# A change to a kernel

A Trainium2 kernel in Tile for eight cores. Each change is traced through the code before it is run; then its result is given, and at the end why.

## The inputs

From the reference program:

~~~python
D_MODEL = 1024
BATCH = 1
SEQ = 1024
DEPTH = 1
N_MIXERS = 3
NORM_EPS = 1e-6
POOL_WINDOWS = (2, 4, 8, 16)
POOL_GROUPS = len(POOL_WINDOWS)
POOL_CH = D_MODEL // POOL_GROUPS
SCONV_WIDTH = 3
SSM_EXPAND = 2
SSM_D_INNER = SSM_EXPAND * D_MODEL
SSM_HEAD_DIM = 64
SSM_HEADS = SSM_D_INNER // SSM_HEAD_DIM
SSM_GROUPS = 4
SSM_STATE = 128
SSM_CONV_WIDTH = 4
SSM_CHUNK = 128
SSM_CONV_DIM = SSM_D_INNER + 2 * SSM_GROUPS * SSM_STATE
SSM_IN_DIM = SSM_D_INNER + SSM_CONV_DIM + SSM_HEADS
MOE_GROUPS = 4
MOE_EXPERTS_PER_GROUP = 8
MOE_EXPERTS = MOE_GROUPS * MOE_EXPERTS_PER_GROUP
MOE_TOP_K = 2
MOE_D_FF = 512
MOE_BLOCK = 128
N_POOL_LAYERS = len(range(0, DEPTH, N_MIXERS))
N_SCONV_LAYERS = len(range(1, DEPTH, N_MIXERS))
N_SSM_LAYERS = len(range(2, DEPTH, N_MIXERS))
kernel_name = "hybrid_pool_conv_ssd_hmoe"
~~~

The reference program's inputs, by name, type and shape, before any split over the cores:

~~~text
x: bfloat16 [1, 1024, 1024]
norm_mix: bfloat16 [1, 1024]
norm_ffn: bfloat16 [1, 1024]
norm_final: bfloat16 [1024]
pool_w: bfloat16 [1, 4, 256, 256]
pool_scale: bfloat16 [1, 1024]
sconv_in_w: bfloat16 [0, 1024, 3072]
sconv_taps: bfloat16 [0, 3, 1024]
sconv_out_w: bfloat16 [0, 1024, 1024]
ssm_in_w: bfloat16 [0, 1024, 5152]
ssm_conv_w: bfloat16 [0, 4, 3072]
ssm_conv_b: bfloat16 [0, 3072]
ssm_dt_bias: bfloat16 [0, 32]
ssm_a_log: bfloat16 [0, 32]
ssm_d: bfloat16 [0, 32]
ssm_norm_w: bfloat16 [0, 2048]
ssm_out_w: bfloat16 [0, 2048, 1024]
router_group_w: bfloat16 [1, 1024, 4]
router_group_b: bfloat16 [1, 4]
router_expert_w: bfloat16 [1, 1024, 32]
router_expert_b: bfloat16 [1, 32]
expert_w_gu: bfloat16 [1, 32, 1024, 1024]
expert_w_down: bfloat16 [1, 32, 512, 1024]
~~~

## The kernel

This version passes the check below.

~~~python
import numpy as np
from concourse import mybir
import concourse.bass as bass
from concourse.libnrt import CoreAddress, get_dma_mask_from_physical, logical_to_physical_core_id
BF = mybir.dt.bfloat16
F16 = mybir.dt.float16
F32 = mybir.dt.float32
I32 = mybir.dt.int32
AF = mybir.ActivationFunctionType
OP = mybir.AluOpType
AX = mybir.AxisListType
ALL = [list(range(8))]
EPS = 1e-6
WINDOWS = (2, 4, 8, 16)
CAP = 48
NT = 3
COLS = ((0, 384), (384, 384), (768, 256))
FW = 1032
def input_shard_spec():
    return {}
def pool_tables():
    tab = np.zeros((8, 144, 4, 128), np.float32)
    for core in range(8):
        for g, win in enumerate(WINDOWS):
            for t in range(128):
                pos = core * 128 + t
                cnt = min(pos + 1, win)
                for s in range(t - win + 1, t + 1):
                    if pos - t + s < 0:
                        continue
                    tab[core, s if s >= 0 else 128 + 16 + s, g, t] += 1.0 / cnt
                tab[core, t, g, t] -= 1.0
    return tab.reshape(8, 144, 512)
def half_tables():
    p = np.arange(128)
    ident = np.eye(128)
    tri = (p[:, None] <= p[None, :]).astype(np.float64)
    iota = np.broadcast_to(p[None, :] + 1, (128, 128))
    block = (p[:, None] // 16 == np.arange(32)[None, :] // 4).astype(np.float64)
    return np.concatenate([ident, tri, iota, block], 1).astype(np.float16)
def kernel(tc, ins, outs):
    nc = tc.nc
    V, S, G, T, Y = nc.vector, nc.scalar, nc.gpsimd, nc.tensor, nc.sync
    x_in, wgu_in, wdn_in = ins["x"], ins["expert_w_gu"], ins["expert_w_down"]
    ptab = nc.inline_tensor(pool_tables(), name="ptab")
    htab = nc.inline_tensor(half_tables(), name="htab")
    with (
        tc.sbuf_pool(name="sb", bufs=1) as sb,
        tc.sbuf_pool(name="sb2", bufs=2) as sb2,
        tc.psum_pool(name="ps", bufs=4) as ps,
    ):
        turn = [0]
        def bank(tag=None):
            turn[0] += 1
            t = ps.tile([128, 512], F32, name="acc", tag=tag or ("pa", "pb")[turn[0] % 2])
            return t
        def small(name, shape, dt=F32, tag=None):
            return sb.tile([128] + shape, dt, name=name, tag=tag or name)
        xh, ones, phr = small("xh", [1024], BF), small("ones", [128], BF), small("phr", [2, 512], BF)
        V.memset(xh[:], 0.0)
        V.memset(ones[:], 1.0)
        V.memset(phr[:], 0.0)
        eps = small("eps", [1])
        V.memset(eps[:], EPS)
        nhalf, zero = small("nhalf", [1]), small("zero", [512], BF)
        xhT = small("xhT", [8, 128], BF)
        hc, wr = small("hc", [416], F16), small("wr", [8, 36], BF)
        S.dma_start(out=hc[:], in_=htab[:, :])
        ident, tri, iota = hc[:, 0:128], hc[:, 128:256], hc[:, 256:384]
        block = hc[:, 384:416]
        S.dma_start(out=wr[:, :, 4:36], in_=ins["router_expert_w"][0].rearrange("(o p) e -> p o e", p=128))
        S.dma_start(out=wr[:, :, 0:4], in_=ins["router_group_w"][0].rearrange("(o p) e -> p o e", p=128))
        vt = sb.tile([24, 128], BF, name="vt")
        for k, nm in enumerate(("norm_mix", "pool_scale", "norm_ffn")):
            G.dma_start(out=vt[8 * k:8 * k + 8, :], in_=ins[nm][0].rearrange("(o p) -> o p", p=128))
        nfr = sb.tile([1, 1024], BF, name="nfr")
        G.dma_start(out=nfr[:], in_=ins["norm_final"].rearrange("(a d) -> a d", a=1))
        G.memset(nhalf[:], -0.5)
        G.memset(xhT[:], 0.0)
        G.memset(zero[:], 0.0)
        x, pw, pm = small("x", [1024], BF), small("pw", [4, 2, 256], BF), small("pm", [512])
        ph = sb.tile([16, 512], F32, name="ph")
        psB, nfinB = small("psB", [1024], BF), small("nfinB", [1024], BF)
        bB = small("bB", [36], BF)
        loads = tc.manual_schedule(engines={mybir.EngineType.SP})
        loads.__enter__()
        pid = Y.partition_id()
        Y.dma_start(out=x[:], in_=x_in[0, bass.ds(pid * 128, 128), :])
        Y.dma_start(out=xh[0:16], in_=x_in[0, bass.ds((pid * 128 + 1008) % 1024, 16), :])
        Y.dma_start(out=pw[:], in_=ins["pool_w"][0].rearrange("g (o p) d -> p g o d", p=128))
        Y.dma_start(out=pm[:], in_=ptab[bass.ds(pid, 1), 0:128, :].rearrange("a p f -> (a p) f"))
        Y.dma_start(out=ph[:], in_=ptab[bass.ds(pid, 1), 128:144, :].rearrange("a p f -> (a p) f"))
        Y.dma_start(out=psB[:], in_=ins["pool_scale"][0:1, :].to_broadcast([128, 1024]))
        Y.dma_start(out=bB[:, 0:4], in_=ins["router_group_b"][0:1, :].to_broadcast([128, 4]))
        Y.dma_start(out=bB[:, 4:36], in_=ins["router_expert_b"][0:1, :].to_broadcast([128, 32]))
        gu = {}
        gu0 = small("gu0", [2, 4, 1024], BF)
        def expert(w, e):
            return w[0, bass.ds(pid * 4 + e, 1)].rearrange("a r c -> (a r) c")
        def load_gu(e, h):
            t = gu0[:, h] if e == 0 else small(f"gu{e}{h}", [4, 1024], BF)
            gu[e, h] = t
            load_part(e, h, 0)
            if e != 2 or h != 0:
                load_part(e, h, 1)
        def load_part(e, h, q):
            Y.dma_start(out=gu[e, h][:, 2 * q:2 * q + 2, :], in_=expert(wgu_in, e).rearrange("(o p) f -> p o f", p=128)
                        [:, 4 * h + 2 * q:4 * h + 2 * q + 2, :])
        load_gu(0, 0)
        load_gu(0, 1)
        load_gu(1, 0)
        load_gu(1, 1)
        load_gu(2, 0)
        loads.__exit__(None, None, None)
        def rstd_of(ssqs, name, n=128):
            ms = small(name + "_ms", [1])
            r = small(name, [1])
            V.tensor_scalar(ms[:n], ssqs[0][:n], 1.0 / 1024, EPS, OP.mult, OP.add)
            for s in ssqs[1:]:
                V.scalar_tensor_tensor(ms[:n], s[:n], 1.0 / 1024, ms[:n], OP.mult, OP.add)
            G.tensor_tensor(r[:n], ms[:n], nhalf[:n], OP.pow)
            return r
        junk, junk2, junkh = small("junk", [512], BF), small("junk2", [512], BF), sb.tile([16, 1024], BF, name="junkh")
        in_order = tc.manual_schedule(engines={mybir.EngineType.PE, mybir.EngineType.DVE, mybir.EngineType.Activation})
        in_order.__enter__()
        warm = bank()
        def keep_busy(n, to=None):
            for _ in range(n):
                T.matmul(warm[:, 0:128] if to is None else to, ones[:], ones[:], start=True, stop=True)
        keep_busy(27)
        ssq1 = [small("ssq1a", [1]), small("ssq1b", [1])]
        ssqh = small("ssqh", [1])
        S.activation(junk[:], x[:, 0:512], AF.Square, accum_out=ssq1[0][:])
        V.scalar_tensor_tensor(junk2[:], x[:, 512:1024], 1.0, x[:, 512:1024], OP.mult, OP.mult, accum_out=ssq1[1][:])
        r1 = rstd_of(ssq1, "r1")
        S.activation(junkh[:], xh[0:16], AF.Square, accum_out=ssqh[0:16])
        xT = small("xT", [8, 128], BF)
        px = [bank(), bank(), bank()]
        for h in range(2):
            for o in range(4):
                c = 512 * h + 128 * o
                T.matmul(px[h][:, 128 * o:128 * o + 128], x[:, c:c + 128], ident, start=True, stop=True)
        for o in range(8):
            T.matmul(px[2][:, 16 * o:16 * o + 16], xh[0:16, 128 * o:128 * o + 128], ident[0:16, 0:16],
                     start=True, stop=True)
        V.tensor_copy(xT[:, 0:4, :].rearrange("p o t -> p (o t)"), px[0][:])
        S.copy(xT[:, 4:8, :].rearrange("p o t -> p (o t)"), px[1][:])
        rh = rstd_of([ssqh], "rh", 16)
        V.tensor_copy(xhT[:, :, 0:16], px[2][:, 0:128].rearrange("p (o t) -> p o t", o=8))
        pwT = small("pwT", [4, 2, 256], BF)
        def transpose_pw(g):
            pt = bank()
            for kd in range(2):
                for kc in range(2):
                    c = 256 * kd + 128 * kc
                    T.matmul(pt[:, c:c + 128], pw[:, g, kc, 128 * kd:128 * kd + 128], ident, start=True, stop=True)
            S.copy(pwT[:, g].rearrange("p k c -> p (k c)"), pt[:])
        transpose_pw(0)
        transpose_pw(1)
        pt = bank()
        T.matmul(pt[:, 0:24], vt[:], ident[0:24, 0:24], start=True, stop=True)
        vec = small("vec", [24])
        V.tensor_copy(vec[:], pt[:, 0:24])
        transpose_pw(2)
        transpose_pw(3)
        pmr = small("pmr", [2, 512], BF)
        V.tensor_scalar(pmr[:, 0], pm[:], r1[:], None, OP.mult)
        V.tensor_scalar(phr[0:16, 0], ph[:], rh[0:16], None, OP.mult)
        def col(k):
            return vec[:, 8 * k:8 * k + 8].unsqueeze(2).to_broadcast([128, 8, 36])
        w1f, wpf, w2f = small("w1f", [8, 36]), small("wpf", [8, 36]), small("w2f", [8, 36])
        w1, wp, w2 = small("w1", [2, 8, 36], BF), small("wp", [2, 8, 36], BF), small("w2", [2, 8, 36], BF)
        def split(src, t):
            V.tensor_copy(t[:, 0], src[:])
            V.tensor_tensor(t[:, 1], src[:], t[:, 0], OP.subtract)
        V.tensor_tensor(w1f[:], wr[:], col(2), OP.mult)
        V.tensor_tensor(wpf[:], w1f[:], col(1), OP.mult)
        split(wpf, wp)
        G.tensor_scalar(pm[:], pm[:], r1[:], None, OP.mult)
        G.tensor_tensor(pmr[:, 1], pm[:], pmr[:, 0], OP.subtract)
        G.tensor_scalar(ph[:], ph[:], rh[0:16], None, OP.mult)
        G.tensor_tensor(phr[0:16, 1], ph[:], phr[0:16, 0], OP.subtract)
        pp_ = [bank(), bank()]
        for h in range(2):
            for o in range(4):
                c, g = 512 * h + 128 * o, 2 * h + o // 2
                T.matmul(pp_[h][:, 128 * o:128 * o + 128], x[:, c:c + 128], pmr[:, 0, 128 * g:128 * g + 128],
                         start=True, stop=False)
                T.matmul(pp_[h][:, 128 * o:128 * o + 128], xh[:, c:c + 128], phr[:, 0, 128 * g:128 * g + 128],
                         start=False, stop=True)
        pTs, pws = small("pTs", [8, 128], BF), small("pws", [8, 256], BF)
        for o in range(8):
            S.mul(pTs[:, o, :], pp_[o // 4][:, 128 * (o % 4):128 * (o % 4) + 128], vec[:, o:o + 1])
        def scaled_pw(h):
            V.tensor_tensor(pws[:, 4 * h:4 * h + 4, :].rearrange("p (g o) d -> p g o d", o=2), pw[:, 2 * h:2 * h + 2],
                            psB[:, 512 * h:512 * h + 512].rearrange("p (g d) -> p g d", g=2).unsqueeze(2)
                            .to_broadcast([128, 2, 2, 256]), OP.mult)
        scaled_pw(0)
        scaled_pw(1)
        pt = bank()
        for o in range(8):
            g, kc = o // 2, o % 2
            for a, kd in ((0, 0), (0, 1), (1, 0), (1, 1)):
                T.matmul(pt[:, 36 * o:36 * o + 36], pwT[:, g, kd, 128 * kc:128 * kc + 128],
                         wp[:, a, 2 * g + kd, :], start=kd + a == 0, stop=kd + a == 2)
        V.tensor_tensor(w2f[:], pt[:, 0:288].rearrange("p (o e) -> p o e", o=8), col(0), OP.mult)
        split(w2f, w2)
        split(w1f, w1)
        x1p = [bank(), bank()]
        ssq2 = [small("ssq2a", [1]), small("ssq2b", [1])]
        def mix(h):
            for g in range(2):
                c = 512 * h + 256 * g
                T.matmul(x1p[h][:, 256 * g:256 * g + 256], ident, x[:, c:c + 256], start=True, stop=False)
                for k in range(2):
                    o = 4 * h + 2 * g + k
                    T.matmul(x1p[h][:, 256 * g:256 * g + 256], pTs[:, o, :], pws[:, o, :], start=False, stop=k == 1)
            S.activation(junk[:], x1p[h][:], AF.Square, accum_out=ssq2[h][:])
        mix(0)
        pz = bank()
        for b, lhs in enumerate((xT, xhT)):
            for g in range(4):
                c = 144 * b + 36 * g
                for k in range(2):
                    o = 2 * g + k
                    for a in range(2):
                        T.matmul(pz[:, c:c + 36], lhs[:, o, :], w2[:, a, o, :], start=k + a == 0, stop=k + a == 2)
        mix(1)
        z = small("z", [2, 2, 4, 36], BF)
        zf = z[:].rearrange("p a b g e -> p a (b g e)")
        V.tensor_copy(zf[:, 0], pz[:, 0:288])
        V.tensor_tensor(zf[:, 1], pz[:, 0:288], zf[:, 0], OP.subtract)
        r2 = rstd_of(ssq2, "r2")
        h2 = small("h2", [1024], BF)
        for h in range(2):
            S.mul(h2[:, 512 * h:512 * h + 512], x1p[h][:], r2[:])
        pl = bank()
        for o in range(8):
            for a in range(2):
                T.matmul(pl[:, 0:36], xT[:, o, :], w1[:, a, o, :], start=o + a == 0, stop=False)
        for a, c in ((0, 0), (1, 0), (0, 1)):
            for g in range(4):
                T.matmul(pl[:, 0:36], pmr[:, a, 128 * g:128 * g + 128], z[:, c, 0, g, :], start=False, stop=False)
                T.matmul(pl[:, 0:36], phr[:, a, 128 * g:128 * g + 128], z[:, c, 1, g, :],
                         start=False, stop=c == 1 and g == 3)
        keep_busy(28)
        lg = small("lg", [36])
        V.scalar_tensor_tensor(lg[:], pl[:, 0:36], r2[:], bB[:], OP.mult, OP.add)
        gmx, pen, lgm, top = small("gmx", [1]), small("pen", [4]), small("lgm", [4, 8]), small("top", [8])
        ngm, eg, sg = small("ngm", [1]), small("eg", [4]), small("sg", [1])
        nm1, ex, den = small("nm1", [1]), small("ex", [32]), small("den", [1])
        lgf = lgm[:].rearrange("p g e -> p (g e)")
        V.tensor_reduce(gmx[:], lg[:, 0:4], AX.X, OP.max)
        V.tensor_scalar(pen[:], lg[:, 0:4], gmx[:], -1e30, OP.is_lt, OP.mult)
        G.tensor_scalar(ngm[:], gmx[:], -1.0, None, OP.mult)
        V.tensor_tensor(lgm[:], lg[:, 4:36].rearrange("p (g e) -> p g e", g=4),
                        pen[:].unsqueeze(2).to_broadcast([128, 4, 8]), OP.add)
        S.activation(eg[:], lg[:, 0:4], AF.Exp, bias=ngm[:], accum_out=sg[:])
        V.max(top[:], lgf)
        hf = small("hf", [8])
        V.tensor_reduce(hf[:], lgf.rearrange("p (c e) -> p c e", c=8), AX.X, OP.max)
        G.tensor_scalar(nm1[:], top[:, 0:1], -1.0, None, OP.mult)
        use = small("use", [8], BF)
        us = use[:]
        V.tensor_scalar(us, hf[:], top[:, 1:2], None, OP.is_ge)
        pq = bank()
        T.matmul(pq[:, 0:8], tri, us, start=True, stop=True)
        keep_busy(10)
        S.activation(ex[:], lgf, AF.Exp, bias=nm1[:])
        x1 = small("x1", [1024])
        for h in range(2):
            S.copy(x1[:, 512 * h:512 * h + 512], x1p[h][:])
        q1 = small("q1", [8])
        V.tensor_tensor(q1[:], pq[:, 0:8], us, OP.mult)
        ohr = small("ohr", [NT, 8, 16], BF)
        ohf = [ohr[:, j].rearrange("p s a -> p (s a)") for j in range(NT)]
        def one_hot_rows(j):
            V.tensor_tensor(ohr[:, j], iota[:, 16 * j:16 * j + 16].unsqueeze(1).to_broadcast([128, 8, 16]),
                            q1[:].unsqueeze(2).to_broadcast([128, 8, 16]), OP.is_equal)
        hs, rv = small("hs", [NT, FW], BF), small("rv", [NT, FW], BF)
        G.memset(hs[:, :, 1028:FW], 0.0)
        gm = small("gm", [NT, 8, 4], F32, "gu21")
        g32 = small("g32", [4, 8], BF)
        def rows(j, h, copy):
            pc = bank()
            T.matmul(pc[:], ohf[j], h2[:, 512 * h:512 * h + 512], start=True, stop=True)
            copy(hs[:, j, 512 * h:512 * h + 512], pc[:])
        one_hot_rows(0)
        one_hot_rows(1)
        rows(0, 0, S.copy)
        V.scalar_tensor_tensor(ex[:], lgf, top[:, 1:2], ex[:], OP.is_ge, OP.mult, accum_out=den[:])
        one_hot_rows(2)
        G.tensor_tensor(den[:], den[:], sg[:], OP.mult)
        rows(0, 1, V.tensor_copy)
        rows(1, 0, S.copy)
        V.reciprocal(den[:], den[:])
        V.tensor_scalar(g32[:].rearrange("p g e -> p (g e)"), ex[:], den[:], None, OP.mult)
        rows(1, 1, V.tensor_copy)
        rows(2, 0, S.copy)
        rows(2, 1, S.copy)
        pg = bank()
        for j in range(NT):
            T.matmul(pg[:, 32 * j:32 * j + 32], ohf[j], g32[:].rearrange("p g e -> p (g e)"), start=True, stop=True)
        V.tensor_tensor(gm[:].rearrange("p j s e -> p j (s e)"), pg[:, 0:32 * NT].rearrange("p (j c) -> p j c", j=NT),
                        block.unsqueeze(1).to_broadcast([128, NT, 32]), OP.mult)
        with nc.allow_low_precision("one nonzero term"):
            V.tensor_reduce(hs[:, :, 1024:1028], gm[:].rearrange("p j s e -> p j e s"), AX.X, OP.add)
        lost, over, bad = small("lost", [1]), small("over", [2], BF), small("bad", [1], I32)
        V.tensor_reduce(lost[:], q1[:], AX.X, OP.max)
        V.tensor_scalar(over[:, 0:1], lost[:], float(CAP), None, OP.is_gt)
        with tc.collective(replica_groups=ALL, shared_outs=[rv[:]], sems=NT) as cc:
            for j in range(NT):
                inc = cc.remote_dma_broadcast_einops(rv[:, j, :], hs[:, j, :], remote_sem=cc.sems[j],
                                                     rearrange="R (S a) d -> S (R a) d")
            for j in range(NT):
                cc.wait_inc(cc.sems[j], inc, acquire=[rv[:, j, :]])
        x1h, x1l = small("x1h", [1024], BF), small("x1l", [1024], BF)
        def split_x1():
            G.tensor_copy(x1h[:], x1[:])
            G.tensor_tensor(x1l[:], x1[:], x1h[:], OP.subtract)
        split_x1()
        loads = tc.manual_schedule(engines={mybir.EngineType.SP})
        loads.__enter__()
        load_gu(2, 1)
        load_part(2, 0, 1)
        load_gu(3, 0)
        load_gu(3, 1)
        dn = []
        for c, (c0, w) in enumerate(COLS):
            dn.append(small(f"dn{c}", [4, 4, w], BF))
            for e in range(4):
                Y.dma_start(out=dn[c][:, e], in_=expert(wdn_in, e).rearrange("(k p) d -> p k d", p=128)[:, :, c0:c0 + w])
        loads.__exit__(None, None, None)
        for h in range(2):
            pt = bank()
            T.matmul(pt[:], ones[0:1, :], nfr[:, 512 * h:512 * h + 512], start=True, stop=True)
            S.copy(nfinB[:, 512 * h:512 * h + 512], pt[:])
        cmb = small("cmb", [NT, 128], BF)
        pcm = bank()
        for j in range(NT):
            T.matmul(pcm[:, 128 * j:128 * j + 128], ohf[j], ident, start=True, stop=True)
        S.copy(cmb[:].rearrange("p j t -> p (j t)"), pcm[:, 0:NT * 128])
        gate, mask = small("gate", [NT, 4]), small("mask", [NT, 4], BF)
        V.tensor_scalar(mask[:], rv[:, :, 1024:1028], 0.0, None, OP.is_gt)
        V.tensor_copy(gate[:], rv[:, :, 1024:1028])
        mf = mask[:].rearrange("p i e -> p (i e)")
        pgat = [bank("pa") for _ in range(4)]
        pgu = [bank("pb") for _ in range(3)]
        for b in range(4):
            (S.copy if b % 2 else V.tensor_copy)(pgat[b][:], zero[:])
        for b in range(3):
            (V.tensor_copy if b % 2 else S.copy)(pgu[b][:], zero[:])
        S.activation(junk[:, 0:1], hs[:, NT - 1, 512:513], AF.Silu)
        pp = bank("pb")
        keep_busy(27, pp[:, 128:256])
        T.matmul(pp[:, 0:4 * NT], tri, mf, start=True, stop=False)
        for i in range(NT - 1):
            T.matmul(pp[:, 4 * i + 4:4 * NT], ones[:],
                     mask[:, i:i + 1, :].to_broadcast([128, NT - 1 - i, 4]), start=False, stop=i == NT - 2)
        for i in range(NT):
            T.matmul(pp[:, 16:20], ones[:], mask[:, i, :], start=i == 0, stop=i == NT - 1)
        keep_busy(12, pgu[2][:, 0:128])
        in_order.__exit__(None, None, None)
        cnt = small("cnt", [4], I32)
        V.tensor_scalar(cnt[:], pp[:, 16:20], 8.0, 128.0, OP.max, OP.min)
        full = small("full", [1])
        V.tensor_reduce(full[:], pp[:, 16:20], AX.X, OP.max)
        sl = small("sl", [NT, 4])
        V.tensor_tensor(sl[:].rearrange("p i e -> p (i e)"), pp[:, 0:4 * NT], mf, OP.mult)
        shape = []
        def load_shape(e):
            n = nc.values_load(cnt[0:1, e:e + 1], engines=[mybir.EngineType.PE], min_val=8, max_val=128,
                               skip_runtime_bounds_check_because="clamped to 8..128 when it was written")
            r = T.shape_register(e)
            T.move_shape([r], [[(1, n)]])
            shape.append(r)
        OHs, OHg = small("OHs", [NT, 4, 128], BF), small("OHg", [NT, 4, 128], BF)
        pgu.append(bank("pb"))
        S.copy(pgu[3][:], zero[:])
        M = small("M", [4, NT, 128], BF)
        act = small("act", [4, 4, 128], BF, "hs")
        def gather(e):
            load_shape(e)
            for i in range(NT):
                V.tensor_scalar(OHs[:, i, e, :], iota, sl[:, i, e:e + 1], None, OP.is_equal)
            hsel = sb2.tile([128, 8, 128], BF, name="hsel")
            for b in range(2):
                pb = pgat[2 * (e % 2) + b]
                for o in range(4):
                    for i in range(NT):
                        c = 128 * (4 * b + o)
                        T.matmul(pb[:, 128 * o:128 * o + 128].shape_from_register(shape[e]), rv[:, i, c:c + 128],
                                 OHs[:, i, e, :].shape_from_register(shape[e]), start=i == 0, stop=i == NT - 1)
                if b:
                    for o in range(4):
                        S.mul(hsel[:, 4 + o, :], pb[:, 128 * o:128 * o + 128], vec[:, 20 + o:21 + o])
                else:
                    V.tensor_tensor(hsel[:, 0:4, :], pb[:].rearrange("p (o s) -> p o s", o=4),
                                    vec[:, 16:20].unsqueeze(2).to_broadcast([128, 4, 128]), OP.mult)
            return hsel
        def gate_up(e, hsel):
            pg_, pu_ = pgu[2 * (e % 2):2 * (e % 2) + 2]
            for pb, f0 in ((pg_, 0), (pu_, 4)):
                for f in range(4):
                    for o in range(8):
                        T.matmul(pb[:, 128 * f:128 * f + 128].shape_from_register(shape[e]),
                                 gu[e, o // 4][:, o % 4, 128 * (f0 + f):128 * (f0 + f) + 128],
                                 hsel[:, o, :].shape_from_register(shape[e]), start=o == 0, stop=o == 7)
            sig = sb2.tile([128, 512], F32, name="sig")
            S.activation(sig[:], pg_[:], AF.Silu)
            V.tensor_tensor(act[:, e].rearrange("p k s -> p (k s)"), sig[:], pu_[:], OP.mult)
        hsel = gather(0)
        for e in range(4):
            nxt = gather(e + 1) if e < 3 else None
            gate_up(e, hsel)
            hsel = nxt
        for i in range(NT):
            for e in range(4):
                V.tensor_scalar(OHg[:, i, e, :], iota, sl[:, i, e:e + 1], gate[:, i, e:e + 1], OP.is_equal, OP.mult)
        for e in range(4):
            pM = bank()
            for i in range(NT):
                T.matmul(pM[:, 128 * i:128 * i + 128], OHg[:, i, e, :], ident, start=True, stop=True)
            (S.copy if e % 2 else V.tensor_copy)(M[:, e].rearrange("p j r -> p (j r)"), pM[:, 0:128 * NT])
        W0 = COLS[2][0]
        ev = [small("ev0", [8, W0], BF, "gu0"), small("ev1", [8, 1024 - W0], BF, "gu10")]
        rall = small("rall", [8, 1])
        G.memset(ev[0][:], 0.0)
        G.memset(ev[1][:], 0.0)
        G.memset(rall[:], 0.0)
        pads = (8, 0, 0)
        sbk = [small(f"sbk{c}", [NT, w + pads[c]], BF, ("OHs", "pw", "pmr")[c]) for c, (_, w) in enumerate(COLS)]
        rb = [small(f"rb{c}", [NT, w + pads[c]], BF, ("pwT", "pws", "phr")[c]) for c, (_, w) in enumerate(COLS)]
        W00 = COLS[0][1]
        G.memset(sbk[0][:, :, W00:W00 + 8], 0.0)
        G.tensor_scalar(sbk[0][:, 0, W00:W00 + 1], full[:], 128.0, None, OP.is_gt)
        ssq3 = [small(f"ssq3{c}", [1]) for c in range(3)]
        S.activation(junk[:, 0:1], act[:, 3, 3, 127:128], AF.Sqrt, bias=eps[:], scale=0.0)
        def down(c, between=None):
            w = COLS[c][1]
            ysl = [small(f"y{c}{e}", [w], BF) for e in range(4)]
            for e in range(4):
                py = bank()
                for k in range(4):
                    T.matmul(py[:, 0:w], act[:, e, k, :], dn[c][:, e, k, :], start=k == 0, stop=k == 3)
                (S.copy if e % 2 else V.tensor_copy)(ysl[e][:], py[:, 0:w])
            if between:
                between()
            for j in range(NT):
                po = bank()
                for e in range(4):
                    T.matmul(po[:, 0:w], M[:, e, j, :], ysl[e][:], start=e == 0, stop=e == 3)
                (V.tensor_copy if j % 2 else S.copy)(sbk[c][:, j, 0:w], po[:, 0:w])
        def residual(c):
            c0, w = COLS[c]
            for k, part in enumerate((x1h, x1l)):
                T.matmul(pf[c][:, 0:w], ident, part[:, c0:c0 + w], start=k == 0, stop=False)
            for j in range(NT):
                T.matmul(pf[c][:, 0:w], cmb[:, j, :], rb[c][:, j, 0:w], start=False, stop=j == NT - 1)
            S.activation(junk[:, 0:w], pf[c][:, 0:w], AF.Square, accum_out=ssq3[c][:])
            if c < 2:
                V.tensor_tensor(mine[0][:, c0:c0 + w], pf[c][:, 0:w], nfinB[:, c0:c0 + w], OP.mult)
        def to_rank0(cc, sends, waits):
            for arm in tc.SwitchCoreId([mybir.EngineType.Pool]):
                me = arm.logical % 8
                base = arm.logical - me
                tgt = logical_to_physical_core_id(base, arm.node_id_4)
                ta = CoreAddress.from_physical(tgt)
                for dst, src, sem in sends:
                    cc.remote_dma(dst[:, me, :], src[:], remote_sem=sem, pid=ta.pnc, routing_id=ta.rid,
                                  dma_engine_mask=get_dma_mask_from_physical(arm.pa.phys, tgt))
                if me == 0:
                    tot = sum(bin(get_dma_mask_from_physical(logical_to_physical_core_id(base + r, arm.node_id_4),
                                                             tgt)).count("1") for r in range(8))
                    for dst, sem in waits:
                        cc.wait_inc(sem, tot, acquire=[dst[:]])
        def dense():
            V.memset(cmb[:], 0.0)
            h2T = small("h2T", [8, 128], BF, "gu30")
            for h in range(2):
                pt = bank()
                for o in range(4):
                    c = 512 * h + 128 * o
                    T.matmul(pt[:, 128 * o:128 * o + 128], h2[:, c:c + 128], ident, start=True, stop=True)
                V.tensor_tensor(h2T[:, 4 * h:4 * h + 4, :], pt[:].rearrange("p (o t) -> p o t", o=4),
                                vec[:, 16 + 4 * h:20 + 4 * h].unsqueeze(2).to_broadcast([128, 4, 128]), OP.mult)
            wg = [small(f"wg{h}", [4, 1024], BF, ("gu11", "gu20")[h]) for h in range(2)]
            wd = small("wd", [4, 1024], BF, "gu21")
            ad, num, gs = small("ad", [4, 128], BF), small("num", [1]), small("gs", [1])
            gsel = small("gsel", [32])
            V.memset(num[:], 1.0)
            with tc.For_i(0, 32, 1) as i:
                wi = wgu_in[0, bass.ds(i, 1)].rearrange("a r c -> (a r) c").rearrange("(o p) f -> p o f", p=128)
                for h in range(2):
                    Y.dma_start(out=wg[h][:], in_=wi[:, 4 * h:4 * h + 4, :])
                Y.dma_start(out=wd[:], in_=wdn_in[0, bass.ds(i, 1)].rearrange("a r c -> (a r) c")
                            .rearrange("(k p) d -> p k d", p=128))
                pab = [bank(), bank()]
                for f in range(8):
                    for o in range(8):
                        T.matmul(pab[f // 4][:, 128 * (f % 4):128 * (f % 4) + 128],
                                 wg[o // 4][:, o % 4, 128 * f:128 * f + 128], h2T[:, o, :], start=o == 0, stop=o == 7)
                sig = sb2.tile([128, 512], F32, name="sig")
                S.activation(sig[:], pab[0][:], AF.Silu)
                V.tensor_tensor(ad[:].rearrange("p k s -> p (k s)"), sig[:], pab[1][:], OP.mult)
                V.scalar_tensor_tensor(gsel[:], iota[:, 0:32], num[:], g32[:].rearrange("p g e -> p (g e)"),
                                       OP.is_equal, OP.mult, accum_out=gs[:])
                V.tensor_scalar(num[:], num[:], 1.0, None, OP.add)
                for h in range(2):
                    hs_ = slice(512 * h, 512 * h + 512)
                    py = bank()
                    for k in range(4):
                        T.matmul(py[:], ad[:, k, :], wd[:, k, hs_], start=k == 0, stop=k == 3)
                    V.scalar_tensor_tensor(x1[:, hs_], py[:], gs[:], x1[:, hs_], OP.mult, OP.add)
        mine = [small("mine0", [W0], BF), small("mine1", [1024 - W0], BF)]
        with tc.collective(replica_groups=ALL, shared_outs=[t[:] for t in rb + ev + [rall]], sems=6) as cc:
            def back(c):
                return cc.remote_dma_broadcast_einops(rb[c][:], sbk[c][:], remote_sem=cc.sems[c],
                                                      rearrange="R (S a) j d -> S (R a) j d")
            down(0)
            inc = back(0)
            down(1)
            back(1)
            tail = {mybir.EngineType.PE, mybir.EngineType.DVE, mybir.EngineType.Activation, mybir.EngineType.Pool}
            def count_lost():
                cc.wait_inc(cc.sems[0], inc, acquire=[rb[0][:]])
                V.tensor_copy(over[:, 1:2], rb[0][:, 0, W00:W00 + 1])
                pb = bank()
                for k in range(2):
                    T.matmul(pb[:, 0:1], ones[:], over[:, k:k + 1], start=k == 0, stop=k == 1)
                V.tensor_copy(bad[:], pb[:, 0:1])
            in_order = tc.manual_schedule(engines=tail)
            in_order.__enter__()
            down(2, count_lost)
            back(2)
            cc.wait_inc(cc.sems[1], inc, acquire=[rb[1][:]])
            pf = [bank(), bank()]
            residual(0)
            residual(1)
            flag = nc.values_load(bad[0:1, 0:1], min_val=0, max_val=256,
                                  skip_runtime_bounds_check_because="a count of at most 256 flags")
            in_order.__exit__(None, None, None)
            with tc.If(flag != 0):
                dense()
                split_x1()
                residual(0)
                residual(1)
                S.activation(junk[:, 0:1], eps[:], AF.Sqrt)
            to_rank0(cc, [(ev[0], mine[0], cc.sems[3])], [])
            in_order = tc.manual_schedule(engines=tail)
            in_order.__enter__()
            b3, r3 = small("b3", [1]), small("r3", [1])
            V.scalar_tensor_tensor(b3[:], ssq3[0][:], 1.0 / 1024, eps[:], OP.mult, OP.add)
            V.scalar_tensor_tensor(b3[:], ssq3[1][:], 1.0 / 1024, b3[:], OP.mult, OP.add)
            cc.wait_inc(cc.sems[2], inc, acquire=[rb[2][:]])
            pf.append(bank())
            residual(2)
            S.activation(r3[:], ssq3[2][:], AF.Sqrt, bias=b3[:], scale=1.0 / 1024)
            V.reciprocal(r3[:], r3[:])
            V.scalar_tensor_tensor(mine[1][:], pf[2][:, 0:1024 - W0], r3[:], nfinB[:, W0:1024], OP.mult, OP.mult)
            in_order.__exit__(None, None, None)
            to_rank0(cc, [(rall, r3, cc.sems[4]), (ev[1], mine[1], cc.sems[5])],
                     [(ev[0], cc.sems[3]), (rall, cc.sems[4]), (ev[1], cc.sems[5])])
        out = outs[0][0].rearrange("(r p) f -> p r f", p=128)
        Y.dma_start(out=out[:, :, W0:1024], in_=ev[1][:])
        for r in range(8):
            if r in (4, 7):
                S.mul(ev[0][:, r, :], ev[0][:, r, :], rall[:, r, :])
            else:
                V.tensor_scalar(ev[0][:, r, :], ev[0][:, r, :], rall[:, r, :], None, OP.mult)
        for r0, r1_ in ((0, 2), (2, 5), (5, 8)):
            Y.dma_start(out=out[:, r0:r1_, 0:W0], in_=ev[0][:, r0:r1_, :])
~~~

## The check

Each version is built for the chip and then run in the instruction-level simulator with its race detector on. The run must end, and the outputs must be finite and agree with the reference within bounds. A version can fail by a data race, a semaphore race, a deadlock, NaN or inf, wrong values, a read of memory that it has not written, or a refusal by the build. The simulator fills memory that was never written with NaN and refuses most reads of bytes that still belong to an earlier tile. Tile gives a tile its slot at its first write; tiles of one tag take their slots in the order in which the code first writes them, while other ready work may be reordered; a deadlock over slots is found when the kernel is built.

## Change 1, to the kernel above

~~~diff
--- before.py
+++ after.py
@@ -314,11 +314,6 @@
                                                      rearrange="R (S a) d -> S (R a) d")
             for j in range(NT):
                 cc.wait_inc(cc.sems[j], inc, acquire=[rv[:, j, :]])
-        x1h, x1l = small("x1h", [1024], BF), small("x1l", [1024], BF)
-        def split_x1():
-            G.tensor_copy(x1h[:], x1[:])
-            G.tensor_tensor(x1l[:], x1[:], x1h[:], OP.subtract)
-        split_x1()
         loads = tc.manual_schedule(engines={mybir.EngineType.SP})
         loads.__enter__()
         load_gu(2, 1)
@@ -341,9 +336,6 @@
             T.matmul(pcm[:, 128 * j:128 * j + 128], ohf[j], ident, start=True, stop=True)
         S.copy(cmb[:].rearrange("p j t -> p (j t)"), pcm[:, 0:NT * 128])
         gate, mask = small("gate", [NT, 4]), small("mask", [NT, 4], BF)
-        V.tensor_scalar(mask[:], rv[:, :, 1024:1028], 0.0, None, OP.is_gt)
-        V.tensor_copy(gate[:], rv[:, :, 1024:1028])
-        mf = mask[:].rearrange("p i e -> p (i e)")
         pgat = [bank("pa") for _ in range(4)]
         pgu = [bank("pb") for _ in range(3)]
         for b in range(4):
@@ -352,6 +344,9 @@
             (V.tensor_copy if b % 2 else S.copy)(pgu[b][:], zero[:])
         S.activation(junk[:, 0:1], hs[:, NT - 1, 512:513], AF.Silu)
         pp = bank("pb")
+        V.tensor_scalar(mask[:], rv[:, :, 1024:1028], 0.0, None, OP.is_gt)
+        V.tensor_copy(gate[:], rv[:, :, 1024:1028])
+        mf = mask[:].rearrange("p i e -> p (i e)")
         keep_busy(27, pp[:, 128:256])
         T.matmul(pp[:, 0:4 * NT], tri, mf, start=True, stop=False)
         for i in range(NT - 1):
@@ -451,15 +446,16 @@
                 for e in range(4):
                     T.matmul(po[:, 0:w], M[:, e, j, :], ysl[e][:], start=e == 0, stop=e == 3)
                 (V.tensor_copy if j % 2 else S.copy)(sbk[c][:, j, 0:w], po[:, 0:w])
+        vs = [small(f"v{c}", [w], BF if c < 2 else F32) for c, (_, w) in enumerate(COLS)]
         def residual(c):
             c0, w = COLS[c]
-            for k, part in enumerate((x1h, x1l)):
-                T.matmul(pf[c][:, 0:w], ident, part[:, c0:c0 + w], start=k == 0, stop=False)
+            pf = bank()
             for j in range(NT):
-                T.matmul(pf[c][:, 0:w], cmb[:, j, :], rb[c][:, j, 0:w], start=False, stop=j == NT - 1)
-            S.activation(junk[:, 0:w], pf[c][:, 0:w], AF.Square, accum_out=ssq3[c][:])
+                T.matmul(pf[:, 0:w], cmb[:, j, :], rb[c][:, j, 0:w], start=j == 0, stop=j == NT - 1)
+            V.tensor_tensor(vs[c][:], pf[:, 0:w], x1[:, c0:c0 + w], OP.add)
+            S.activation(junk[:, 0:w], vs[c][:], AF.Square, accum_out=ssq3[c][:])
             if c < 2:
-                V.tensor_tensor(mine[0][:, c0:c0 + w], pf[c][:, 0:w], nfinB[:, c0:c0 + w], OP.mult)
+                V.tensor_tensor(mine[0][:, c0:c0 + w], vs[c][:], nfinB[:, c0:c0 + w], OP.mult)
         def to_rank0(cc, sends, waits):
             for arm in tc.SwitchCoreId([mybir.EngineType.Pool]):
                 me = arm.logical % 8
@@ -534,7 +530,6 @@
             down(2, count_lost)
             back(2)
             cc.wait_inc(cc.sems[1], inc, acquire=[rb[1][:]])
-            pf = [bank(), bank()]
             residual(0)
             residual(1)
             flag = nc.values_load(bad[0:1, 0:1], min_val=0, max_val=256,
@@ -542,7 +537,6 @@
             in_order.__exit__(None, None, None)
             with tc.If(flag != 0):
                 dense()
-                split_x1()
                 residual(0)
                 residual(1)
                 S.activation(junk[:, 0:1], eps[:], AF.Sqrt)
@@ -553,20 +547,20 @@
             V.scalar_tensor_tensor(b3[:], ssq3[0][:], 1.0 / 1024, eps[:], OP.mult, OP.add)
             V.scalar_tensor_tensor(b3[:], ssq3[1][:], 1.0 / 1024, b3[:], OP.mult, OP.add)
             cc.wait_inc(cc.sems[2], inc, acquire=[rb[2][:]])
-            pf.append(bank())
             residual(2)
             S.activation(r3[:], ssq3[2][:], AF.Sqrt, bias=b3[:], scale=1.0 / 1024)
             V.reciprocal(r3[:], r3[:])
-            V.scalar_tensor_tensor(mine[1][:], pf[2][:, 0:1024 - W0], r3[:], nfinB[:, W0:1024], OP.mult, OP.mult)
+            V.scalar_tensor_tensor(mine[1][:], vs[2][:], r3[:], nfinB[:, W0:1024], OP.mult, OP.mult)
             in_order.__exit__(None, None, None)
             to_rank0(cc, [(rall, r3, cc.sems[4]), (ev[1], mine[1], cc.sems[5])],
                      [(ev[0], cc.sems[3]), (rall, cc.sems[4]), (ev[1], cc.sems[5])])
         out = outs[0][0].rearrange("(r p) f -> p r f", p=128)
-        Y.dma_start(out=out[:, :, W0:1024], in_=ev[1][:])
         for r in range(8):
             if r in (4, 7):
                 S.mul(ev[0][:, r, :], ev[0][:, r, :], rall[:, r, :])
             else:
                 V.tensor_scalar(ev[0][:, r, :], ev[0][:, r, :], rall[:, r, :], None, OP.mult)
-        for r0, r1_ in ((0, 2), (2, 5), (5, 8)):
+        for r0, r1_ in ((0, 1), (1, 3), (3, 5), (5, 8)):
             Y.dma_start(out=out[:, r0:r1_, 0:W0], in_=ev[0][:, r0:r1_, :])
+            if r0 == 0:
+                Y.dma_start(out=out[:, :, W0:1024], in_=ev[1][:])
~~~

### Trace

1. The diff, hunk by hunk.
 - Hunk 1 deletes `x1h`, `x1l`, `split_x1` and its call: two [128, 1024] bf16 tiles and two Pool instructions.
 - Hunks 2 and 3 move the `mask` and `gate` writes and the name `mf` below the zeroing of `pgat` and `pgu`, the Silu warm-up and `pp = bank("pb")`.
 - Hunk 4 adds `vs` (tags `v0`, `v1` bf16 384 wide, `v2` fp32 256 wide). `residual` now takes its own `bank()`, sums only `cmb` × `rb`, adds `x1` on Vector into `vs[c]`, and squares and scales from `vs[c]`.
 - Hunks 5 to 7 delete `pf = [bank(), bank()]`, `split_x1()` inside the `If`, and `pf.append(bank())`; `mine[1]` reads `vs[2]`.
 - Hunk 8 regroups the output DMAs and moves the `ev[1]` one after the first `ev[0]` one.

2. Does any reader of a deleted name remain? `x1h` and `x1l` were read only in `residual`, whose line is replaced; `split_x1` was called twice and both calls go. `pf` as a list was indexed in `residual` and the `mine[1]` line; both are rewritten. The deleted Pool pair carried no wait for anyone else: the three `cc.wait_inc(cc.sems[j], inc, acquire=[rv[:, j, :]])` lines stand before it and remain. Space: 4096 bytes per partition leave, 768 + 768 + 1024 = 2560 arrive, so usage falls.

3. Can the moved `mask` close a slot cycle? Vector is in manual order here.
 - Its new order is the zeroing of `pgat[0]`, `pgat[2]`, `pgu[1]`, then `mask`, then `gate`. Scalar zeroes `pgat[1]`, `pgat[3]`, `pgu[0]`, `pgu[2]`.
 - Each zeroing needs a slot whose previous tile has been read. Earlier tiles of `pa` and `pb` include the `pc` tiles, `pg`, the two `pt` of `nfinB`, `pcm`, and before them `x1p`, `pl`, `pq`. Their readers are `rows` copies, the `gm` multiply, `S.copy(nfinB...)`, `S.copy(cmb...)`, `S.copy(x1...)`, `lg`, `q1`: all precede the zeroing on their engines.
 - None of those readers needs `mask`, `gate` or `rv`. `warm` has its last matmuls in `keep_busy(10)`, also earlier.
 The zeroing thus proceeds without `rv`, and the later wait for `rv` delays `mask` and what follows it, not the zeroing.

4. Are `mask`, `gate`, `mf` written before use? First reader of `mf` is `T.matmul(pp[:, 0:4 * NT], tri, mf, ...)`, after the moved lines. `keep_busy(27, pp[:, 128:256])` reads only `ones`. `pp` still gets its slot at that first PE write, after three `pgu` writes in code order, and `pgu[3]` is first written later still. The `pb` count stays four plus one, with `pgu[3]` taking a slot released by some earlier tile as before. Nothing here changes the order of first writes in a tag.

5. Bank rotation. `bank()` flips `turn`. Outside the `If`, the old code made two calls before `residual(0)` and one before `residual(2)`; the new code makes one inside each call: again 2 and 1. In the `If`, `dense` makes 2 + 4 calls, and two more now come from the residuals; 8 is even, so the parity after it is unchanged. Could a slot stay held? Each new `pf` has one reader, `V.tensor_tensor(vs[c][:], pf[:, 0:w], x1[...])`, right behind its matmuls, so for c = 0 and 1 it is released sooner than the old tiles, which lived over the `If`. Inside the `If` these tiles are first written and last read within the block, as `dense`'s own are. No cycle appears.

6. The accumulation group. For c = 0, j = 0: `start=True`, `stop=False`; j = 1: neither; j = 2: `stop=True`. One group of 384 columns in its own bank: 1536 of 2048 bytes. The Trainium skill's PSUM page says the first matmul must clear the written bits and the rest add; with the identity matmuls gone, `start=j == 0` supplies that. Columns read are 0:w, all written. c = 2 uses 256 columns.

7. Operand legality. The add has one PSUM fp32 input and one SBUF fp32 input; the Vector limit of one PSUM tensor input holds. Output goes to SBUF bf16, or fp32 for c = 2. Is a bf16 `add` output a low-precision refusal? It is elementwise, not a reduction; `split` already writes bf16 from a `tensor_tensor` subtract. The square reads SBUF into `junk[:, 0:w]`, w ≤ 384 of 512, with fp32 `accum_out`. `mine[1]` reads `vs[2]` fp32, pointer `r3`, and `nfinB`, all SBUF from partition 0: no differing quadrants.

8. Is `x1` intact and complete when read so late? It is written by two `S.copy(x1[:, 512 * h...], x1p[h][:])`, 1024 columns, under a tag of its own that nobody reuses. Only `dense` alters it, in the `If`. Reads: 0:384, 384:768, 768:1024. Tile tracks Scalar's write against Vector's read.

9. The `If` branch values. `dense` clears `cmb` and adds each expert's result into `x1`. Then `residual(0)` gives `pf` = 0 and `vs[0]` = the updated `x1`: right. `ssq3[0]`, `ssq3[1]`, `mine[0]` are all rewritten before `b3` reads the two sums and `to_rank0` sends `mine[0]`. `residual(2)` after the block reads zeroed `cmb` and updated `x1`. When the branch is skipped, the first pass's values stand. Is there a write-after-read trouble on `vs[0]`, rewritten in the block? Its readers are the square and the `mine` multiply, both tracked.

10. In-order tail. Vector: add 0, multiply 0, add 1, multiply 1; Scalar: square 0, square 1; PE: groups 0 and 1. Each edge points forward: PE to add, add to square and multiply. `residual(2)`: PE waits for `rb[2]` through `cc.wait_inc(cc.sems[2], ...)`, then add, square, Sqrt, reciprocal, multiply. No backward edge; no semaphore index changes.

11. Rounding. `vs[0]` and `vs[1]` are bf16, so 768 columns get one more rounding of up to about 2^-8 before the multiply by `nfinB`, whose result was already bf16. The square sum takes the rounded values too, but the errors average over many terms. Meanwhile `x1` enters in fp32 directly. This is of the order of the output's own rounding; the bounds are not printed.

12. Output. Groups (0,1), (1,3), (3,5), (5,8) cover rows 0 to 7 once. Each `ev[0]` DMA follows the scaling of its rows in the code, so Tile orders it; `ev[1]` is not altered after its acquire, so moving its DMA is harmless. Destination columns 0:768 and 768:1024 are disjoint.

13. Weighing. No slot cycle, unwritten read, illegal operand or lost wait was found. The riskiest new access is `V.tensor_tensor(vs[c][:], pf[:, 0:w], x1[:, c0:c0 + w], OP.add)`, closed by `start=j == 0` for the bank and by the two `S.copy(x1...)` lines with `x1`'s own tag. What remains is the additional bf16 rounding against unprinted bounds, which looks small. The forecast is a pass.

Verdict before the run: it passes the check (chance of passing: 90 in 100).

### Result

The version passed the check.

## Why change 1 passed

A near version deadlocked:

~~~text
concourse.bass_interp.DeadlockException: Deadlock detected!
Tile acc_1378 (needed by I-1362, BassTileLoopBlock from kernel.py::488) is waiting for a slot of tag 'pb' of pool 'ps' (bufs=4); only 3 of that tag's slots are held (by acc_1261, acc_1262, acc_1263), but this control-flow block can't start until as many are free as its body uses.
If the tiles on a line above must be live at the same time, raise bufs= for their tag or give some of them another tag.
Core 0, ins I-1460, InstTensorCopy from kernel.py::451 deadlocked waiting for instruction I-1453, InstTensorScalarPtr from kernel.py::510 to complete in instruction I-1460
[cut]
~~~

From that version to this one (the hunks that bear on the fault; one other is left out):

~~~diff
--- before.py
+++ after.py
@@ -443,18 +443,18 @@
                 between()
             for j in range(NT):
-                po = bank("pa" if c == 2 else None)
+                po = bank()
                 for e in range(4):
                     T.matmul(po[:, 0:w], M[:, e, j, :], ysl[e][:], start=e == 0, stop=e == 3)
                 (V.tensor_copy if j % 2 else S.copy)(sbk[c][:, j, 0:w], po[:, 0:w])
-        def start_residual(c):
-            c0, w = COLS[c]
-            S.copy(pf[c][:, 0:w], x1[:, c0:c0 + w])
+        vs = [small(f"v{c}", [w], BF if c < 2 else F32) for c, (_, w) in enumerate(COLS)]
         def residual(c):
             c0, w = COLS[c]
+            pf = bank()
             for j in range(NT):
-                T.matmul(pf[c][:, 0:w], cmb[:, j, :], rb[c][:, j, 0:w], start=False, stop=j == NT - 1)
+                T.matmul(pf[:, 0:w], cmb[:, j, :], rb[c][:, j, 0:w], start=j == 0, stop=j == NT - 1)
+            V.tensor_tensor(vs[c][:], pf[:, 0:w], x1[:, c0:c0 + w], OP.add)
+            S.activation(junk[:, 0:w], vs[c][:], AF.Square, accum_out=ssq3[c][:])
             if c < 2:
-                V.tensor_tensor(mine[0][:, c0:c0 + w], pf[c][:, 0:w], nfinB[:, c0:c0 + w], OP.mult)
-            S.activation(junk[:, 0:w], pf[c][:, 0:w], AF.Square, accum_out=ssq3[c][:])
+                V.tensor_tensor(mine[0][:, c0:c0 + w], vs[c][:], nfinB[:, c0:c0 + w], OP.mult)
         def to_rank0(cc, sends, waits):
             for arm in tc.SwitchCoreId([mybir.EngineType.Pool]):
@@ -522,13 +522,10 @@
                 cc.wait_inc(cc.sems[0], inc, acquire=[rb[0][:]])
                 V.tensor_copy(over[:, 1:2], rb[0][:, 0, W00:W00 + 1])
-                pb = bank("pa")
+                pb = bank()
                 for k in range(2):
                     T.matmul(pb[:, 0:1], ones[:], over[:, k:k + 1], start=k == 0, stop=k == 1)
                 V.tensor_copy(bad[:], pb[:, 0:1])
-                for c in range(3):
-                    start_residual(c)
             in_order = tc.manual_schedule(engines=tail)
             in_order.__enter__()
-            pf = [bank("pb") for _ in COLS]
             down(2, count_lost)
             back(2)
@@ -541,6 +538,4 @@
             with tc.If(flag != 0):
                 dense()
-                for c in range(3):
-                    start_residual(c)
                 residual(0)
                 residual(1)
@@ -556,5 +551,5 @@
             S.activation(r3[:], ssq3[2][:], AF.Sqrt, bias=b3[:], scale=1.0 / 1024)
             V.reciprocal(r3[:], r3[:])
-            V.scalar_tensor_tensor(mine[1][:], pf[2][:, 0:1024 - W0], r3[:], nfinB[:, W0:1024], OP.mult, OP.mult)
+            V.scalar_tensor_tensor(mine[1][:], vs[2][:], r3[:], nfinB[:, W0:1024], OP.mult, OP.mult)
             in_order.__exit__(None, None, None)
             to_rank0(cc, [(rall, r3, cc.sems[4]), (ev[1], mine[1], cc.sems[5])],
~~~

The likeliest break was the residual's PSUM use around `with tc.If(flag != 0)`. In this version each `residual(c)` takes `pf = bank()`, and one instruction, `V.tensor_tensor(vs[c][:], pf[:, 0:w], x1[:, c0:c0 + w], OP.add)`, reads it right behind its matmuls. The sum then lives in SBUF as `vs[c]`, so no PSUM tile stays live across a control-flow block.

The near version allocated `pf = [bank("pb") for _ in COLS]` and filled all three in `count_lost` through `start_residual`. `pf[2]` is still read by the `mine[1]` line after the `If`, and `pf[0]` and `pf[1]` are also used inside it. The message says three `pb` slots are held (acc_1261, acc_1262, acc_1263: the three tiles of `pf`, the only earlier `pb` tiles still in use there) while a `BassTileLoopBlock`, the `For_i` in `dense` (the kernel's only loop block), waits because it "can't start until as many are free as its body uses". With `bufs=4` one slot is free. That body calls `bank()` four times, alternating `pa` and `pb`, so two per tag.

The deciding rule, that a block needs its slots free at its start, comes from the message. The group is also sound without the seed: `start=j == 0` overwrites, and `x1` is added on Vector.

On a chip. No chip run of this version is shown, and a pass in the simulator leaves that open.

The trace in hindsight. Step 5 decided it: the new `pf` "is released sooner than the old tiles, which lived over the `If`". It did not state the message's rule that the loop block needs its body's slots free before it starts; the two calls per tag in the loop meet four free `pb` slots if nothing is held. Step 5 says "`dense` makes 2 + 4 calls"; recounted, two in the `h2T` loop, then `pab` two and `py` two: correct. Step 8's "Only `dense` alters it" holds after the two copies. Step 11 rested on unprinted bounds; the pass settles that bf16 `vs[0]` and `vs[1]` stay within them in the simulator. Whether the run took the `If` is not shown. Two of its details are false, and neither bears on the verdict. Step 1 names a hunk 8, but the diff has seven hunks, and the output DMAs are regrouped in hunk 7. Step 2 says `x1h` and `x1l` were read only in `residual`, but the subtract in `split_x1` also read `x1h`; that line is deleted too, so no reader remains.

To carry over. When a change moves PSUM tiles across a Tile `If` or loop, count per tag the slots still held at the block's start by tiles that its body does not use, and compare the rest with the slots that its body uses.
